# A change to a kernel

A Trainium2 kernel in raw Bass. Each change is traced through the code before it is run; then its result is given, and at the end why.

## The inputs

From the reference program:

~~~python
D_MODEL = 1024
BATCH = 1
SEQ = 256
DEPTH = 1
HEAD_DIM = 64
NSA_HEADS = D_MODEL // (2 * HEAD_DIM)
NSA_KV_GROUPS = max(1, NSA_HEADS // 4)
NSA_HPG = NSA_HEADS // NSA_KV_GROUPS
NSA_CMP_LEN = 32
NSA_CMP_STRIDE = 16
NSA_CMP_HID = 128
NSA_SEL_BLOCK = 64
NSA_SEL_TOP = 16
NSA_WINDOW = 512
NSA_Q_CHUNK = 64
MOBA_HEADS = D_MODEL // (2 * HEAD_DIM)
MOBA_BLOCK = 256
MOBA_TOP = 3
MOBA_Q_CHUNK = 32
N_EXPERTS = 32
TOP_K = 4
D_FF = 1024
SWIGLU_LIMIT = 7.0
SWIGLU_ALPHA = 1.702
MOE_BLOCK = 128
EPS = 1e-6
NEG = -1e30
FORCE_SCORE = 1e4
NSA_W = NSA_HEADS * HEAD_DIM
NSA_KV_W = NSA_KV_GROUPS * HEAD_DIM
MOBA_W = MOBA_HEADS * HEAD_DIM
MIX_W = NSA_W + MOBA_W
IN_WIDTHS = (NSA_W, NSA_KV_W, NSA_KV_W, NSA_KV_W, NSA_KV_W, NSA_KV_W, NSA_KV_W,
             3 * NSA_HEADS, MOBA_W, MOBA_W, MOBA_W)
IN_W = sum(IN_WIDTHS)
_gather_blocks = jax.vmap(jax.vmap(lambda blocks, idx: blocks[idx]))
DEPTH_2 = 2
N_META = 16
N_MIXERS = 2
SB_HEADS = 16
Q_BLOCK = 128
LRU_BLOCKS = 8
def setup_inputs(seed=0):
    out = dict(first_inputs(seed))
    for name, value in second_inputs(seed + 1).items():
        if name != "x":
            out[name + "_2"] = value
    return out
def setup_inputs(seed=0):
    import zlib
    import numpy as np
    out = dict(_drawn_inputs(seed))
    spreads = {}
    factors = {'ada_b': 2.932,
     'ln1_g': 8.0,
     'ln2_g': 4.435,
     'nsa_q_gain': 8.0,
     'nsa_k_gain': 8.0,
     'nsa_cmp_pos': 3.545,
     'moba_q_gain': 8.0,
     'moba_k_gain': 8.0,
     'router_b': 3.46,
     'exp_b1': 8.0,
     'exp_b2': 42.502,
     'norm_mix_2': 3.074,
     'lru_conv_b_2': 49.584,
     'lru_b_rg_2': 200.0,
     'lru_b_ig_2': 163.539,
     'norm_final_2': 23.533,
     'norm_mlp_2': 6.531}
    for name, (base, spread) in spreads.items():
        noise = np.random.default_rng([zlib.crc32(name.encode()), seed]).standard_normal(out[name].shape)
        drawn = base * np.exp(spread * noise) if base else spread * noise
        out[name] = jnp.asarray(drawn.astype(out[name].dtype))
    for name, factor in factors.items():
        out[name] = (out[name] * factor).astype(out[name].dtype)
    return out
~~~

## The kernel

This version passes the check below. Parts that the changes do not touch are left out, as marked.

~~~python
from contextlib import ExitStack
import numpy as np
import concourse.bass as bass
from concourse import mybir
F32 = mybir.dt.float32
BF16 = mybir.dt.bfloat16
I32 = mybir.dt.int32
ALU = mybir.AluOpType
ACT = mybir.ActivationFunctionType
AX = mybir.AxisListType
ds = bass.ds
P = 128
D = 1024
C = D // P
T = 256
META = 16
TT = META + T
DH = 64
# ... lines 19 to 26 left out
FLAT = 30.0
# ... lines 28 to 35 left out
A_LOADS = ([("ada", 0, k) for k in range(4)]
           + [load for c in range(6) for load in (("in", 0, c), ("ada", 1 + c // 4, c % 4))]
           + [("cmp", 0, 0), ("ada", 2, 2), ("ada", 2, 3)] + [("wout", 0, h) for h in range(2)])
A_CMP, A_N = A_LOADS.index(("cmp", 0, 0)), len(A_LOADS)
# ... lines 40 to 48 stand in the diff
PC_C, PC_ADAB, PC_LN1, PC_LN2, PC_CONVW = 0, 8, 56, 64, 72
PC_CONVB, PC_BRG, PC_BIG, PC_LAM, PC_NMIX, PC_NMLP, PC_NFIN, PC_GAIN, PC_POS = 128, 136, 144, 152, 160, 176, 192, 200, 204
PARAM_ROWS = (104, 108)
PARAMS = ([("c", 0, 8), ("ada_b", 8, 48), ("ln1_g", 56, 8), ("ln2_g", 64, 8), ("lru_conv_w_2", 72, 32)],
          [("lru_conv_b_2", 0, 8), ("lru_b_rg_2", 8, 8), ("lru_b_ig_2", 16, 8), ("lru_lambda_2", 24, 8),
           ("norm_mix_2", 32, 16), ("norm_mlp_2", 48, 16), ("norm_final_2", 64, 8),
# ... lines 55 to 61 stand in the diff
    amount, out = [0] * RING, []
    for n, (kind, *_) in enumerate(loads):
        r = (first + n) % RING
        amount[r] += 16 * DMAS_OF.get(kind, 1)
# ... lines 66 to 69 left out
def a_freed(n):
    kind, layer, c = A_LOADS[n]
    return {"ada": ("mod_parts", 4 * layer + c + 1), "in": ("z_done", 2 * (c + 1)),
            "cmp": ("cmp_hidden", 1), "wout": ("wout_done", 4 * (c + 1))}[kind]
def pass_freed(p, part):
    return ("w1_parts", p * 4 + (part + 1)) if part < 4 else ("w2_parts", p * 2 + (part - 3))
def b_freed(n):
    kind, layer, c = B_LOADS[n]
    if kind == "down" and c % 4 < 3:
        return "down_parts", 6 * layer + 3 * (c // 4) + c % 4 + 1
    if kind == "down":
# ... lines 81 to 86 stand in the diff
    return META if norm_number >= 3 else 0
def slope(head):
    return 2.0 ** -(head + 1)
class Chain:
    def __init__(self, eng, sem):
        self.eng, self.sem, self.n, self.base = eng, sem, 0, 0
    def link(self, ins):
        ins.then_inc(self.sem, 1)
        self.n += 1
        self.eng.wait_ge(self.sem, self.base + self.n)
# ... lines 97 to 99 left out
    def take(self, *shape, dt=F32):
        size = int(np.prod(shape))
        words = size if dt in (F32, I32) else (size + 1) // 2
        part = self.arena[:, self.at:self.at + words]
        self.at += words
        assert self.at <= ARENA, self.at
        if dt != F32:
            part = part.bitcast(dt)
        names = "abcd"[:len(shape)]
        if len(shape) > 1:
            part = part.rearrange(f"p ({' '.join(names)}) -> p {' '.join(names)}",
                                  **{n: s for n, s in zip(names[1:], shape[1:])})
        return part
class Memory:
    def __init__(self, nc, ctx):
        def sb(name, shape, dt=F32):
            return ctx.enter_context(nc.sbuf_tensor(name, shape, dt))
        self.ring = sb("ring", [P, RING, SLOT])
        self.xT = sb("xT", [P, C, TT])
        self.hn = sb("hn", [P, C, TT])
# ... lines 120 to 125 left out
        self.ones = sb("ones", [P, P])
# ... lines 127 to 132 left out
        self.ps = ctx.enter_context(nc.psum_tensor("ps", [P, 8, 512], F32))
# ... lines 134 to 148 left out
        self.bias = a.take(4, SCORES)
# ... lines 150 to 162 left out
        self.gates = a.take(2, 24)
# ... lines 164 to 194 left out
        self.lin = a.take(512)
# ... lines 196 to 223 left out
        a = Area(arena)
        self.bq = a.take(C, TT)
        self.bk = a.take(C, 2, TT)
# ... lines 227 to 233 stand in the diff
        self.mones = a.take(P)
        self.bmask = a.take(432, dt=BF16)
        self.identb = a.take(P, dt=BF16)
# ... lines 237 to 240 left out
        self.gx = a.take(C, TT)
        self.g3 = a.take(C, TT)
        self.rec = a.take(C, TT + 4)
        self.u = a.take(C, TT)
        self.r = a.take(C, TT)
        self.ig = a.take(C, TT)
        self.la = a.take(C, TT)
        self.am = a.take(C, TT)
        self.th = a.take(C, TT)
        self.hs = a.take(C, TT)
        self.lamc = a.take(4, C)
        self.out_tok = Area(arena).take(2, D)
    def bank(self, b):
        return self.ps[:, b, :]
# ... lines 255 to 268 left out
a_ready a_turned aT_ready w2_parts y_ready scattered added
acc_turned x2_ready
b_root b_rstd b_squared b_h_ready
# ... lines 272 to 278 stand in the diff
    def __init__(self, nc, ctx):
        self.sem = {name: ctx.enter_context(nc.semaphore(name)) for name in SEMAPHORES}
        self.loaded = [ctx.enter_context(nc.semaphore(f"loaded{s}")) for s in range(RING)]
# ... lines 282 to 285 left out
def program_sync(nc, sp, m, s, a):
    def slot(n):
        return m.ring[:, n, :]
    def source(kind, layer, c):
        if kind == "ada":
            src = a["ada_w"][0, 2 * P * c:2 * P * (c + 1), 2048 * layer:2048 * (layer + 1)]
            return [(slice(0, P), 4096, 2048, src.rearrange("(k p) n -> p k n", p=P))]
        if kind == "in":
            c0, w = IN_CHUNKS[c]
            return [(slice(0, P), 8 * w, w, a["w_in"][0, :, c0:c0 + w].rearrange("(k p) n -> p k n", p=P))]
        if kind == "cmp":
            return [(slice(0, P), 4096, P, a["nsa_cmp_w1"][0].rearrange("v (k p) n -> p (v k) n", p=P))]
        if kind == "wout":
            src = a["w_out"][0].rearrange("(b h i d) n -> b h d i n", b=2, h=2, i=4)
            return [(slice(64 * h, 64 * h + 64), 2048, 512, src[b, h, :, :, 512 * c:512 * c + 512])
                    for h in range(2) for b in range(2)]
        if kind == "gates":
            return [(slice(0, P), 1024, P, a[name][0].rearrange("n i j -> i n j"))
                    for name in ("lru_w_rg_2", "lru_w_ig_2")]
        if kind == "down":
            half, group = c // 4, c % 4
            src = a["mlp_w_down_2"][layer, D * group:D * (group + 1), 512 * half:512 * half + 512]
# ... lines 308 to 313 stand in the diff
        for q, (rows, words, width, src) in enumerate(source(*load_of)):
            at = words * (q % 2)
            dst = m.ring[rows, n, at:at + words].rearrange("p (k n) -> p k n", n=width)
            sp.dma_start(dst, src).then_inc(sem, 16)
    def wait_for(signal):
        name, value = signal
        sp.wait_ge(s[name], value)
    sp.wait_ge(s["p0_loaded"], 16 * len(PARAMS[0]))
    for n, load_of in enumerate(A_LOADS):
        if n >= RING:
            wait_for(a_freed(n - RING))
        load(A_AT[n][0], load_of, s.loaded[A_AT[n][0]])
    def load_part(part, expert):
        if part < 4:
# ... lines 328 to 330 left out
            sp.dma_start(m.ring[:, r, :].rearrange("p (k n) -> p k n", n=2 * FF), src).then_inc(s.loaded[r], 16)
        else:
            src = a["exp_w2"][0, ds(expert, 1), 512 * (part - 4):512 * (part - 3), :]
            src = src.rearrange("e (k p) n -> p (e k) n", p=P)
            sp.dma_start(m.w2[:, part - 4, :].rearrange("p (k n) -> p k n", n=D),
                         src).then_inc(s.w2_loaded[part - 4], 16)
    for part in range(PASS_LOADS):
        if part < 4:
            wait_for(a_freed(A_N + part - RING))
        elif part == 4:
            sp.wait_ge(s["x1_ready"], C)
        load_part(part, 0)
    sp.wait_ge(s["routed"], 1)
    passes = sp.value_load(m.passes[0:1, 0:1], min_val=EXPERTS, max_val=MAX_PASSES)
    with sp.Fori(0, passes - 1) as p:
        expert = sp.value_load(m.table[0:1, 1, ds(p + 1, 1)], min_val=0, max_val=EXPERTS - 1)
# ... lines 347 to 349 left out
    sp.wait_ge(s["w1_parts"], passes * 4)
    for n, load_of in enumerate(B_LOADS):
        if n >= RING:
            wait_for(b_freed(n - RING))
        load(B_AT[n][0], load_of, s.b_loaded[B_AT[n][0]])
def program_gpsimd(nc, pool, m, s, a):
    g = nc.gpsimd
    chain = Chain(pool, s["pool_chain"])
    link = chain.link
    link(g.memset(m.ident[:], 0.0))
    link(g.affine_select(out=m.ident[:], in_=m.ident[:], pattern=[[-1, P]], compare_op=ALU.not_equal,
                         fill=1.0, base=0, channel_multiplier=1))
    link(g.memset(m.ones[:], 1.0))
# ... lines 363 to 371 left out
    link(g.affine_select(out=m.dist[:, 0:P], in_=m.dist[:, 0:P], pattern=[[-1, P]], compare_op=ALU.is_ge,
                         fill=FAR, base=0, channel_multiplier=1))
    link(g.affine_select(out=m.dist[:, P:384], in_=m.dist[:, P:384], pattern=[[-1, 2 * P]],
                         compare_op=ALU.is_ge, fill=FAR, base=P, channel_multiplier=1))
    link(g.iota(m.cdist, pattern=[[P, 2], [-16, 16]], base=-15, channel_multiplier=1,
                allow_small_or_imprecise_dtypes=True))
    link(g.tensor_scalar(m.cdist, m.cdist, -0.5, None, ALU.add))
    link(g.affine_select(out=m.cdist, in_=m.cdist, pattern=[[P, 2], [-16, 16]], compare_op=ALU.is_ge,
                         fill=FAR, base=-31, channel_multiplier=1))
    link(g.memset(m.cmask, 1.0))
    link(g.affine_select(out=m.cmask, in_=m.cmask, pattern=[[P, 2], [0, 8], [-16, 16]],
                         compare_op=ALU.is_ge, fill=0.0, base=-31, channel_multiplier=1))
    for i in range(4):
        for h in range(2):
# ... lines 386 to 388 left out
            link(g.tensor_scalar(m.bias[:, i, 256 * h:256 * h + 256], m.dist[:, P:384], -sl, None, ALU.mult))
            link(g.tensor_scalar(m.bias[:, i, 512 + P * h:512 + P * h + P], m.dist[:, 0:P], -sl, None, ALU.mult))
# ... lines 391 to 409 left out
    link(g.affine_select(out=m.upper, in_=m.upper, pattern=[[1, P]], compare_op=ALU.is_gt, fill=0.0,
                         base=0, channel_multiplier=-1))
    link(g.iota(m.slots.rearrange("p (d n) -> p d n", d=2), pattern=[[0, 2], [1, CAP]], base=0,
                channel_multiplier=0, allow_small_or_imprecise_dtypes=True))
    link(g.iota(m.rowno, pattern=[[0, 1]], base=0, channel_multiplier=1,
                allow_small_or_imprecise_dtypes=True))
# ... lines 416 to 419 left out
        link(g.affine_select(out=part, in_=part, pattern=[[-1, EXPERTS]], compare_op=ALU.is_equal,
                             fill=0.0, base=0, channel_multiplier=1))
# ... lines 422 to 432 left out
    for q in (1, 2):
        for r in range(q, 3):
            rows = slice(32 * r, 32 * r + 32)
# ... lines 436 to 440 left out
    link(g.affine_select(out=m.lower, in_=m.lower, pattern=[[-1, P]], compare_op=ALU.is_ge, fill=0.0,
                         base=0, channel_multiplier=1))
    link(g.memset(m.mones, -1.0))
    link(g.memset(m.identb, 0.0))
    link(g.affine_select(out=m.identb, in_=m.identb, pattern=[[-1, P]], compare_op=ALU.not_equal,
                         fill=1.0, base=0, channel_multiplier=1))
    link(g.memset(m.bmask, 0.0))
    for at, n in ((0, TT), (TT, TT - P), (2 * TT - P, META)):
        part = m.bmask[:, at:at + n]
        link(g.affine_select(out=part, in_=part, pattern=[[1, n]], compare_op=ALU.is_gt, fill=NEG,
                             base=0, channel_multiplier=-1))
# ... lines 452 to 461 stand in the diff
    return (0, u // 2, u % 2) if u < 8 else (1, u - 8, None)
def program_tensor(nc, pe, m, s, a):
    mm, turn = nc.tensor.matmul, nc.tensor.transpose
    ident = m.ident[:]
    bank = m.bank
# ... lines 467 to 487 left out
    def sum_squares(signal, base, out, lo, per):
        for c in range(C):
            if c % per == 0:
                pe.wait_ge(s[signal], base + c // per + 1)
            last = mm(out, m.ones[:], m.sq[:, c, lo:TT], start=(c == 0), stop=(c == C - 1))
        last.then_inc(s["norm_summed"], 1)
    sum_squares("squared", 0, bank(7)[:, 0:T], META, 2)
    def modulation_part(group, k):
        w = a_slot(A_LOADS.index(("ada", group, k))).rearrange("p (k n) -> p k n", n=2048)
        for kk in range(2):
            for r in range(4):
                last = mm(bank(MOD_BANK[group])[32 * r:32 * r + 32, :], m.condR[:, 2 * k + kk, :],
# ... lines 500 to 517 left out
    for c in range(C):
        last = turn(bank(4)[:, META * c:META * c + META], m.meta_tok[0:META, P * c:P * c + P],
                    ident[0:META, 0:META])
# ... lines 521 to 540 left out
    def turned_pairs(b, at, i0):
        for i in (i0, i0 + 1):
            for t in range(2):
                col = 256 * (i - i0) + P * t
                last = turn(bank(b)[:, col:col + P], m.z[:, t, at + P * i:at + P * i + P], ident)
        last.then_inc(s["turned"], 1)
    def turned_twice(b, kv):
        for g in range(2):
            for t in range(2):
                col = 256 * g + P * t
# ... lines 551 to 589 left out
        last = mm(bank(2)[0:64, 64 * v:64 * v + 64], m.hidT[:, 64 * v:64 * v + 64], m.cw2[:, v, :],
                  start=True, stop=True)
# ... lines 592 to 703 left out
        last = turn(bank(4)[:, P + P * t:P + P * t + P], m.wtile[:, t, :], ident)
# ... lines 705 to 707 left out
    mm(bank(5)[0:1, 2 * P:3 * P], m.column[:, 1:2], ident, start=True, stop=True).then_inc(s["plan_turned"], 1)
# ... lines 709 to 715 left out
    def gather():
        for t in range(2):
            for h in range(2):
                last = mm(bank(0)[64 * h:64 * h + 64, :], m.sel[:, t, :],
# ... lines 720 to 725 left out
    def scatter(p):
        pe.wait_ge(s["y_ready"], p)
        pe.wait_ge(s["selz_ready"], p)
        for n in range(4):
            t, h = n // 2, n % 2
            pe.wait_ge(s["added"], p * 4 + (n + 3))
            mm(bank(6 + n % 2), m.selz[:, h, P * t:P * t + P], m.y, start=True,
# ... lines 733 to 740 left out
    with pe.Fori(0, passes) as p:
        pe.wait_ge(s["hTe_ready"], p + 1)
        pe.wait_ge(s["u_read"], p)
        for part in range(2):
            for h in range(2):
                mm(bank(2 + part)[64 * h:64 * h + 64, :], m.hot,
                   m.b1parts[:, part, 512 * h:512 * h + 512], start=True, stop=False)
        for kk in range(4):
# ... lines 749 to 751 left out
            for k in (2 * kk, 2 * kk + 1):
                lhs = m.hTe[:, k % 4, 64 * (k // 4):64 * (k // 4) + 64]
                for part in range(2):
                    for h in range(2):
                        at = FF * part + 512 * h
                        last = mm(bank(2 + part)[64 * h:64 * h + 64, :], lhs,
# ... lines 758 to 774 left out
        for half in range(2):
            pe.wait_ge(s.w2_loaded[half], p * 16 + 16)
            w = m.w2[:, half, :].rearrange("p (k n) -> p k n", n=D)
            for q in range(4):
                for h in range(2):
                    last = mm(bank(5)[64 * h:64 * h + 64, :], m.aT[:, q, 64 * half:64 * half + 64],
                              w[:, q, 512 * h:512 * h + 512], start=(half == 0 and q == 0),
                              stop=(half == 1 and q == 3))
            last.then_inc(s["w2_parts"], 1)
    scatter(passes)
    pe.wait_ge(s["added"], passes * 4 + 8)
    for n in range(C):
# ... lines 787 to 798 stand in the diff
    def norm(number):
        pe.wait_ge(s["b_squared"], C * (number + 1))
        lo = first_token(number)
# ... lines 802 to 811 stand in the diff
    for n in range(6):
        t, h = n // 2, n % 2
        rows = min(P, TT - P * t)
        for q in range(4):
            last = turn(bank(n)[0:rows, P * q:P * q + P], m.bv[:, 4 * h + q, P * t:P * t + rows], ident)
        last.then_inc(s["v_turned"], 1)
# ... lines 818 to 824 stand in the diff
            mm(out[:, TT:416], m.bk[:, i, h, P:2 * P], m.bq[:, i, P:TT], start=False, stop=False,
               skip_group_check=True)
            last = mm(out[0:META, 416:432], m.bk[:, i, h, 2 * P:TT], m.bq[:, i, 2 * P:TT],
                      start=False, stop=False, skip_group_check=True)
# ... lines 829 to 835 stand in the diff
            last = mm(out[:, 400:416], m.mones, sp[:, 416:432], start=False, stop=True,
# ... lines 837 to 843 stand in the diff
                last = mm(out[64 * h:64 * h + 64, q0:TT], v, m.w[:, i % 2, h, at:at + TT - q0],
# ... lines 845 to 870 stand in the diff
        for half in range(2):
            for group in range(4):
                w = b_slot(l_down + 4 * half + group)
                for q in range(4):
                    for k in range(C):
                        f = C * group + k
                        if half == 0 and q == 0:
                            pe.wait_ge(s["mlp_ready"], 32 * layer + f + 1)
                        last = mm(bank(4 * half + q)[:, lo:TT], w[:, k, P * q:P * q + P], m.mlp[:, f, lo:TT],
                                  start=(f == 0), stop=(f == 31))
                    if group == 3:
                        last.then_inc(s["chunk_done"], 1)
                if group < 3:
# ... lines 884 to 909 stand in the diff
    for n in range(4):
        t, c0 = n // 2, 4 * (n % 2)
        for c in range(c0, c0 + 4):
            last = turn(bank(n)[:, P * (c - c0):P * (c - c0) + P],
                        m.hn[:, c, META + P * t:META + P * t + P], ident)
        last.then_inc(s["final_turned"], 1)
GELU_A, GELU_B = 0.044715, 0.7978845608028654
def program_scalar(nc, act, m, s, a):
    f = nc.scalar.activation
    bank = m.bank
    def copy(dst, src, name, scale=1.0):
        f(dst, src, ACT.Copy, scale=scale).then_inc(s[name], 1)
# ... lines 922 to 935 left out
    act.dma_start(m.meta_tok[0:META, :], a["meta_tokens_2"]).then_inc(s["meta_loaded"], 16)
# ... lines 937 to 940 left out
    f(m.sig, m.prm[:, PC_C:PC_C + C], ACT.Sigmoid).then_inc(s["sig_ready"], 1)
    for b in range(4):
        act.wait_ge(s["x_turned"], b + 1)
        copy(m.xT[:, 2 * b:2 * b + 2, META:TT], bank(1 + b).rearrange("p (c t) -> p c t", c=2), "x_placed")
    for b in range(4):
        act.wait_ge(s["x_placed"], b + 1)
        xs = m.xT[:, 2 * b:2 * b + 2, META:TT]
        f(m.sq[:, 2 * b:2 * b + 2, META:TT], xs, ACT.Square).then_inc(s["squared"], 1)
    act.wait_ge(s["norm_summed"], 1)
    f(m.root[:, 0:T], bank(7)[:, 0:T], ACT.Sqrt, bias=m.eps[:], scale=1.0 / D).then_inc(s["root_ready"], 1)
    for v in range(12):
# ... lines 952 to 954 left out
        dst, src = m.z[:, t, c0:c0 + w], bank(v % 4)[:, 0:w]
        if c in (0, 3, 4):
            dst = dst.rearrange("p (i h d) -> p i h d", h=2, i=4)
            src = src.rearrange("p (h i d) -> p i h d", h=2, i=4)
        copy(dst, src, "z_copied")
        if t == 1 and c in HEAD_NORMS:
            _, heads, s0 = HEAD_NORMS[c]
            act.wait_ge(s["heads_ssq"], c + 1)
            f(m.hroot[:, :, s0:s0 + heads], m.ss[:, :, s0:s0 + heads], ACT.Sqrt, bias=m.eps[:],
              scale=1.0 / DH).then_inc(s["heads_root"], 1)
    act.wait_ge(s["z_copied"], 6)
    f(m.gates, m.z[:, :, Z_G:Z_G + 24], ACT.Sigmoid).then_inc(s["gates_ready"], 1)
    def queries(n, b, q, i0, gain):
        act.wait_ge(s["turned"], n + 1)
        f(m.qT[:, q, i0:i0 + 2, :], bank(b).rearrange("p (i t) -> p i t", i=2), ACT.Copy,
          scale=gain).then_inc(s["turned_act"], 1)
# ... lines 971 to 973 left out
    for h in range(2):
        rows = slice(64 * h, 64 * h + 64)
        last = f(m.kA[rows, h, :, :], bank(2)[rows, :].rearrange("p (b t) -> p b t", b=2), ACT.Copy,
                 scale=m.prm[rows, PC_GAIN + 1:PC_GAIN + 2])
# ... lines 978 to 981 left out
    for h in range(2):
        rows = slice(64 * h, 64 * h + 64)
        last = f(m.kM[rows, 2:4, h, :], bank(0)[rows, :].rearrange("p (i t) -> p i t", i=2), ACT.Copy,
                 scale=m.prm[rows, PC_GAIN + 3:PC_GAIN + 4])
    last.then_inc(s["turned_act"], 1)
    act.wait_ge(s["cmp_tanh_in"], 1)
    f(m.hid2, m.hid2, ACT.Tanh, scale=GELU_B).then_inc(s["cmp_tanh"], 1)
    act.wait_ge(s["cmp_kroot_in"], 1)
    f(m.cstat[0:64, 1:2], m.cstat[0:64, 0:1], ACT.Sqrt, bias=m.eps[0:64, :],
      scale=1.0 / DH).then_inc(s["cmp_kroot"], 1)
    act.wait_ge(s["cmp_exp_in"], 1)
    f(m.ce, m.cs, ACT.Exp).then_inc(s["cmp_exp"], 1)
    for u in range(UNITS + 4):
        if u < UNITS:
# ... lines 996 to 999 left out
            for q, (at, n) in enumerate(((0, 256), (256, 256), (512, P), (640, P))):
                last = f(pr[:, at:at + n], sc[:, at:at + n], ACT.Exp, bias=m.nmax[:, u % 3, q:q + 1],
# ... lines 1002 to 1022 left out
    for c in range(C):
        act.wait_ge(s["x1_ready"], c + 1)
        f(m.sq[:, c, META:TT], m.xT[:, c, META:TT], ACT.Square).then_inc(s["x1_squared"], 1)
    act.wait_ge(s["norm_summed"], 2)
    f(m.root[:, 0:T], bank(7)[:, 0:T], ACT.Sqrt, bias=m.eps[:], scale=1.0 / D).then_inc(s["root_ready"], 1)
    for t in range(2):
        act.wait_ge(s["top_ready"], t + 1)
        f(m.ew[:, t, :], m.padded[:, t, 0:EXPERTS], ACT.Exp, bias=m.nbig[:, t:t + 1]).then_inc(s["gate_exp"], 1)
# ... lines 1031 to 1036 left out
    nc.scalar.preload_act_table(ACT.Sigmoid)
    with act.Fori(0, passes) as p:
        act.wait_ge(s["g_ready"], p + 1)
        f(m.sg, m.g, ACT.Sigmoid, scale=1.702).then_inc(s["sg_ready"], 1)
# ... lines 1041 to 1049 left out
    def norm(number, waits):
        lo = first_token(number)
        for c in range(C):
            act.wait_ge(s[waits[0]], waits[1] + c + 1)
            f(m.sq[:, c, lo:TT], m.xT[:, c, lo:TT], ACT.Square).then_inc(s["b_squared"], 1)
        act.wait_ge(s["norm_summed"], 3 + number)
        f(m.root[:, lo:TT], bank(7)[:, lo:TT], ACT.Sqrt, bias=m.eps[:], scale=1.0 / D).then_inc(s["b_root"], 1)
# ... lines 1057 to 1074 stand in the diff
        for n in range(32):
            act.wait_ge(s["chunk_done"], n_up + n + 1)
            if 32 * layer + n >= 8:
                act.wait_ge(s["mlp_ready"], 32 * layer + n - 7)
            f(m.relu[:, n % 8, lo:TT], bank(n % 8)[:, lo:TT], ACT.Relu).then_inc(s["chunk_act"], 1)
    relus(0, N_UP0)
    norm(2, ("chunk_dve", 32))
    act.wait_ge(s["lam_in"], 1)
# ... lines 1083 to 1100 stand in the diff
    for n in (1, 3):
        act.wait_ge(s["final_turned"], n + 1)
        copy(m.out_tok[:, n // 2, 512:D], bank(n), "out_ready_act")
def program_vector(nc, dve, m, s, a):
    v = nc.vector
    bank = m.bank
    chain = Chain(dve, s["dve_chain"])
    link = chain.link
    def col(at, n=1):
        return m.prm[:, at:at + n]
# ... lines 1111 to 1114 left out
    link(v.tensor_tensor(m.cond, col(PC_C, C), m.sig, ALU.mult))
    v.tensor_copy(m.condR, m.cond.unsqueeze(2).to_broadcast([P, C, 32])).then_inc(s["cond_ready"], 1)
    def modulation(group):
# ... lines 1118 to 1123 left out
        dst = m.modT[:, 16 * group:16 * group + 16].rearrange("p (r q) -> p r q", r=4)
        bias = col(PC_ADAB + 16 * group, 16).rearrange("p (r q) -> p r q", r=4)
        v.tensor_tensor(dst, src, bias, ALU.add).then_inc(s["mod_ready"], 1)
        dve.wait_ge(s["mod_ready"], group + 1)
    def modulated_norm(number, gain, scale, shift):
        link(v.scalar_tensor_tensor(m.affine[:], m.modT[:, scale:scale + C], 1.0, col(gain, C), ALU.add, ALU.mult))
        dve.wait_ge(s["root_ready"], number)
        link(v.reciprocal(m.rstd[:, 0:T], m.root[:, 0:T]))
        first = chain.n
        for c in range(C):
            v.scalar_tensor_tensor(m.hn[:, c, META:TT], m.xT[:, c, META:TT], m.affine[:, c:c + 1],
                                   m.rstd[:, 0:T], ALU.mult, ALU.mult).then_inc(s["dve_chain"], 1)
        chain.n += C
        for c in range(C):
            dve.wait_ge(s["dve_chain"], first + c + 1)
            v.tensor_scalar(m.hn[:, c, META:TT], m.hn[:, c, META:TT], m.modT[:, shift + c:shift + c + 1],
                            None, ALU.add).then_inc(s["h_ready"], 1)
# ... lines 1141 to 1145 left out
    v.tensor_copy(m.xT[:, :, 0:META], bank(4)[:, 0:P].rearrange("p (c t) -> p c t", c=C)).then_inc(s["meta_placed"], 1)
    dve.wait_ge(s["prm_ready"], 2)
    v.tensor_scalar(m.gain8, col(PC_GAIN, 4), DH ** -0.5, None, ALU.mult).then_inc(s["cond_ready"], 1)
    for c, (at, heads, s0) in HEAD_NORMS.items():
# ... lines 1150 to 1153 left out
        v.tensor_reduce(ss, m.zsq[:, :, 0:w].rearrange("p t (h d) -> p t h d", d=DH), AX.X,
                        ALU.add).then_inc(s["heads_ssq"], 1)
# ... lines 1156 to 1166 left out
    def blocks(kv, b, n):
        dve.wait_ge(s["turned"], n + 1)
        dve.wait_ge(s["doubled"], 1)
        for g in range(2):
            for l in range(2):
                rows = slice(64 * l, 64 * l + 64)
# ... lines 1173 to 1184 left out
        last = v.tensor_scalar(m.kM[rows, 0:2, h, :], bank(3)[rows, :].rearrange("p (i t) -> p i t", i=2),
                               m.prm[rows, PC_GAIN + 3:PC_GAIN + 4], None, ALU.mult)
# ... lines 1187 to 1203 left out
    v.tensor_reduce(m.cstat[0:64, 0:1], m.hid2[0:64, 0:64], AX.X, ALU.add).then_inc(s["cmp_kroot_in"], 1)
# ... lines 1205 to 1212 left out
        last = v.tensor_scalar(m.kcz[rows, h, 0:15], bank(2)[rows, 256 + 32 * h:256 + 32 * h + 15],
                               m.prm[rows, PC_GAIN + 1:PC_GAIN + 2], None, ALU.mult)
# ... lines 1215 to 1233 left out
    for u in range(UNITS + 2):
        if u < UNITS:
# ... lines 1236 to 1241 left out
            v.tensor_tensor(sc, m.ps[:, b:b + 2, :].rearrange("p b n -> p (b n)")[:, 0:SCORES],
                            m.bias[:, i, :], ALU.add).then_inc(s["biased"], 1)
# ... lines 1244 to 1269 left out
    for n in range(C):
        dve.wait_ge(s["wout_done"], n + 1)
        xs = m.xT[:, n, META:TT]
        v.scalar_tensor_tensor(xs, bank(n % 4)[:, 0:T], m.modT[:, M_G1 + n:M_G1 + n + 1], xs, ALU.mult,
                               ALU.add).then_inc(s["x1_ready"], 1)
# ... lines 1275 to 1289 left out
        last = v.tensor_scalar(m.wtile[:, t, 0:EXPERTS], m.ew[:, t, :], m.gsum[:, t:t + 1], None, ALU.mult)
# ... lines 1291 to 1320 left out
    v.tensor_reduce(m.column[:, 1:2], code, AX.X, ALU.add).then_inc(s["planned"], 1)
# ... lines 1322 to 1338 left out
    def add(p):
        for n in range(4):
# ... lines 1341 to 1344 left out
            v.tensor_tensor(part, bank(6 + n % 2), part, ALU.add).then_inc(s["added"], 1)
# ... lines 1346 to 1350 left out
    with dve.Fori(0, passes) as p:
# ... lines 1352 to 1360 left out
        v.tensor_scalar(m.lin, bank(3), 7.0, -7.0, ALU.min, ALU.max).then_inc(s["u_read"], 1)
        dve.wait_ge(s["u_read"], p + 1)
        v.scalar_tensor_tensor(m.act, m.lin, 1.0, m.g, ALU.add, ALU.mult).then_inc(s["dve_chain2"], 1)
# ... lines 1364 to 1366 left out
        add(p)
        dve.wait_ge(s["he_turned"], p + 2)
        turned_gather()
    add(passes)
    for n in range(C):
        dve.wait_ge(s["acc_turned"], n + 1)
        xs = m.xT[:, n, META:TT]
        v.scalar_tensor_tensor(xs, bank(n)[:, 0:T], m.modT[:, M_G2 + n:M_G2 + n + 1], xs, ALU.mult,
                               ALU.add).then_inc(s["x2_ready"], 1)
    def norm(number, gain):
        dve.wait_ge(s["b_root"], number + 1)
        lo = first_token(number)
        v.reciprocal(m.rstd[:, lo:TT], m.root[:, lo:TT]).then_inc(s["b_rstd"], 1)
        dve.wait_ge(s["b_rstd"], number + 1)
        for c in range(C):
            v.scalar_tensor_tensor(m.hn[:, c, lo:TT], m.xT[:, c, lo:TT], col(gain + c), m.rstd[:, lo:TT], ALU.mult,
                                   ALU.mult).then_inc(s["b_h_ready"], 1)
    def residual(n0, done, lo=0):
        for n in range(C):
            dve.wait_ge(s["chunk_done"], n0 + n + 1)
            v.tensor_tensor(m.xT[:, n, lo:TT], bank(n)[:, lo:TT], m.xT[:, n, lo:TT], ALU.add).then_inc(s["chunk_dve"], 1)
        dve.wait_ge(s["chunk_dve"], done + C)
    norm(0, PC_NMIX)
    for n in range(24):
        dve.wait_ge(s["chunk_done"], n + 1)
# ... lines 1392 to 1396 left out
        elif n < 16:
            for h in range(2):
                rows = slice(64 * h, 64 * h + 64)
# ... lines 1400 to 1402 left out
        last.then_inc(s["chunk_dve"], 1)
    for n in range(6):
        t, h = n // 2, n % 2
        rows = min(P, TT - P * t)
# ... lines 1407 to 1431 stand in the diff
        norm(number, PC_NMLP + C * layer)
        for n in range(32):
            dve.wait_ge(s["chunk_act"], 32 * layer + n + 1)
            r = m.relu[:, n % 8, lo:TT]
            v.tensor_tensor(m.mlp[:, n, lo:TT], r, r, ALU.mult).then_inc(s["mlp_ready"], 1)
        residual(n_down, done, lo)
    mlp(0, 1, N_DOWN0, 32)
    lam = col(PC_LAM, C)
    link(v.tensor_scalar(m.lamc[:, 1, :], lam, -1.0, 0.0, ALU.mult, ALU.max))
    v.scalar_tensor_tensor(m.lamc[:, 0, :], lam, -1.0, lam, ALU.mult, ALU.max).then_inc(s["lam_in"], 1)
    link(v.memset(m.rec[:, :, 0:3], 0.0))
    dve.wait_ge(s["lam_out"], 1)
# ... lines 1444 to 1464 stand in the diff
    dve.wait_ge(s["r_ready"], 16)
    link(v.tensor_tensor(m.ig, m.ig, m.u, ALU.mult))
# ... lines 1467 to 1480 stand in the diff
    for n in (0, 2):
        dve.wait_ge(s["final_turned"], n + 1)
        v.tensor_copy(m.out_tok[:, n // 2, 0:512], bank(n)).then_inc(s["out_ready_dve"], 1)
# ... lines 1484 to 1489 left out
def build(nc, a, out):
    with ExitStack() as ctx:
# ... lines 1492 to 1495 left out
        def _(sp):
            program_sync(nc, sp, m, s, a)
            for t in range(2):
                sp.wait_ge(s["out_ready_dve"], t + 1)
                sp.wait_ge(s["out_ready_act"], t + 1)
                sp.dma_start(out[0, P * t:P * t + P, :], m.out_tok[:, t, :]).then_inc(s["out_stored"], 16)
            sp.wait_ge(s["out_stored"], 32)
# ... lines 1503 to 1514 left out
def kernel(**inputs):
# ... lines 1516 to 1519 left out
    for name in INPUTS:
        value = np.ascontiguousarray(inputs[name])
        arrays[f"in_{name}"] = value
        aps[name] = nc.dram_tensor(f"in_{name}", value.shape, mybir.dt.from_np(value.dtype),
                                   kind="ExternalInput").ap()
    out = nc.dram_tensor("out", (1, T, D), F32, kind="ExternalOutput").ap()
# ... lines 1526 to 1528 left out
~~~

## The check

Each version is built for the chip and then run in the instruction-level simulator with its race detector on. The run must end, and the outputs must be finite and agree with the reference within bounds. A version can fail by a data race, a semaphore race, a deadlock, NaN or inf, wrong values, a read of memory that it has not written, or a refusal by the build. The simulator fills memory that was never written with NaN and refuses most reads of bytes that still belong to an earlier tile.

## Change 1, to the kernel above

~~~diff
--- before.py
+++ after.py
@@ -40,9 +40,9 @@
 MOD_BANK = (6, 7, 6)
 B_LOADS = ([("qkv", 0, c) for c in range(6)] + [("wo", 0, c) for c in range(2)]
            + [("up", 0, c) for c in range(8)] + [("down", 0, c) for c in range(8)]
-           + [("lin", 0, c) for c in range(4)] + [("gates", 0, 0)] + [("lout", 0, c) for c in range(2)]
+           + [("lin", 0, c) for c in range(3)] + [("gates", 0, 0), ("lin", 0, 3)] + [("lout", 0, c) for c in range(2)]
            + [("up", 1, c) for c in range(8)] + [("down", 1, c) for c in range(8)])
-B_QKV, B_WO, B_UP0, B_DOWN0, B_LIN, B_GATES, B_LOUT, B_UP1, B_DOWN1 = 0, 6, 8, 16, 24, 28, 29, 31, 39
+B_QKV, B_WO, B_UP0, B_DOWN0, B_LIN, B_GATES, B_LIN3, B_LOUT, B_UP1, B_DOWN1 = 0, 6, 8, 16, 24, 27, 28, 29, 31, 39
 DMAS_OF = {"wout": 4, "gates": 2}
 PASS_LOADS = 6
 MAX_PASSES = EXPERTS + T * TOP_K // CAP - 1
@@ -55,7 +55,7 @@
            ("nsa_cmp_pos", 76, 32)])
 GAINS = ("nsa_q_gain", "nsa_k_gain", "moba_q_gain", "moba_k_gain")
 M_SH1, M_SC1, M_G1, M_SH2, M_SC2, M_G2 = 0, 8, 16, 24, 32, 40
-N_QKV, N_WO, N_UP0, N_DOWN0, N_LIN, N_GATE, N_LOUT, N_UP1, N_DOWN1 = 0, 24, 32, 64, 72, 88, 104, 112, 144
+N_QKV, N_WO, N_UP0, N_DOWN0, N_LIN, N_GATE, N_LIN3, N_LOUT, N_UP1, N_DOWN1 = 0, 24, 32, 64, 72, 84, 100, 104, 112, 144
 UNITS = 12
 SCORES = 768
 def slot_amounts(loads, first):
@@ -81,6 +81,8 @@
         return "chunk_done", (N_DOWN0, N_DOWN1)[layer] + 4 * (c // 4 + 1)
     if kind == "gates":
         return "chunk_done", N_GATE + 16
+    if kind == "lin" and c == 3:
+        return "chunk_done", N_LIN3 + 4
     first = {"qkv": N_QKV, "wo": N_WO, "lin": N_LIN, "lout": N_LOUT, "up": (N_UP0, N_UP1)[layer]}[kind]
     return "chunk_done", first + 4 * (c + 1)
 def first_token(norm_number):
@@ -227,7 +229,7 @@
         self.bv = a.take(C, TT)
         self.vtok = a.take(3, D)
         self.bO = a.take(C, TT)
-        self.za = a.take(2, 2, 432)
+        self.za = a.take(3, 2, 432)
         self.sp = a.take(2, 2, 432)
         self.w = a.take(2, 2, 432)
         self.lower = a.take(P)
@@ -272,7 +274,7 @@
 chunk_done down_parts chunk_dve chunk_act v_turned v_placed b_consts
 b_scored b_clamped b_exp b_ln b_sp b_summed b_w b_o_done b_o_copied
 relu_ready mlp_ready
-gate_tanh_in gate_tanh u_ready r_ready lam_in lam_out a_in a_exp mult_in mult_root lru_y
+gate_tanh_in gate_tanh_in2 gate_tanh u_ready r_ready lam_in lam_out a_in a_exp mult_in mult_root lru_y
 final_ready final_turned out_ready_dve out_ready_act out_stored
 """.split()
 class Signals:
@@ -308,6 +310,8 @@
         else:
             name = {"qkv": "sb_w_qkv_2", "wo": "sb_w_o_2", "lin": "lru_w_in_2", "lout": "lru_w_out_2",
                     "up": "mlp_w_up_2"}[kind]
+            if kind == "lin":
+                c = (c + 2) % 4
             src = a[name][layer, :, 512 * c:512 * c + 512]
         return [(slice(0, P), 4096, 512, src.rearrange("(k p) n -> p k n", p=P))]
     def load(n, load_of, sem):
@@ -452,10 +456,11 @@
     link(g.memset(m.bk, 0.0))
     link(g.memset(m.vtok[:, 2, :], 0.0))
     g.memset(m.za[:, 0, 0, 0:1], 0.0).then_inc(s["b_consts"], 1)
-    pool.wait_ge(s["chunk_dve"], 48)
-    link(g.tensor_tensor(m.g3, m.gx, m.gx, ALU.mult))
-    link(g.tensor_scalar(m.g3, m.g3, GELU_A, 1.0, ALU.mult, ALU.add))
-    g.tensor_tensor(m.g3, m.g3, m.gx, ALU.mult).then_inc(s["gate_tanh_in"], 1)
+    pool.wait_ge(s["chunk_dve"], 52)
+    x, x3 = m.gx[:, 0:4, :], m.g3[:, 0:4, :]
+    link(g.tensor_tensor(x3, x, x, ALU.mult))
+    link(g.tensor_scalar(x3, x3, GELU_A, 1.0, ALU.mult, ALU.add))
+    g.tensor_tensor(x3, x3, x, ALU.mult).then_inc(s["gate_tanh_in"], 1)
 def probs_of(m, u):
     return m.probs0 if u % 3 == 0 else m.probs12[:, u % 3 - 1, :]
 def unit_of(u):
@@ -787,12 +792,14 @@
         for t in range(2):
             last = turn(bank(n)[:, P * t:P * t + P], m.acc[:, t, P * n:P * n + P], ident)
         last.then_inc(s["acc_turned"], 1)
-    def dense(n0, load, act, lo=0, waits=None):
+    def dense(n0, load, act, lo=0, waits=None, made=None):
         w = b_slot(load)
         for q in range(4):
             if waits:
                 waits(q)
             for k in range(C):
+                if made and q == 0:
+                    pe.wait_ge(s[made[0]], made[1] + k + 1)
                 last = mm(bank((n0 + q) % 8)[:, lo:TT], w[:, k, P * q:P * q + P], act[:, k, lo:TT],
                           start=(k == 0), stop=(k == C - 1))
             last.then_inc(s["chunk_done"], 1)
@@ -802,10 +809,9 @@
         sum_squares("b_squared", C * number, bank(7)[:, lo:TT], lo, 1)
     pe.wait_ge(s["x2_ready"], C)
     norm(0)
-    pe.wait_ge(s["b_h_ready"], C)
     pe.wait_ge(s["b_rstd"], 1)
     for c in range(6):
-        dense(N_QKV + 4 * c, B_QKV + c, m.hn,
+        dense(N_QKV + 4 * c, B_QKV + c, m.hn, made=("b_h_ready", 0) if c == 0 else None,
               waits=(lambda q, c=c: pe.wait_ge(s["chunk_dve"], 4 * c + q - 7)) if c >= 2 else None)
     pe.wait_ge(s["b_consts"], 1)
     pe.wait_ge(s["chunk_dve"], 24)
@@ -818,7 +824,7 @@
     pe.wait_ge(s["v_placed"], 6)
     def b_score(i):
         for h in range(2):
-            out = bank(2 * (i % 2) + h)
+            out = bank(2 * (i % 3) + h)
             mm(out[:, 0:432], m.identb, m.bmask, start=True, stop=False, skip_group_check=True)
             mm(out[:, 0:TT], m.bk[:, i, h, 0:P], m.bq[:, i, :], start=False, stop=False,
                skip_group_check=True)
@@ -829,7 +835,7 @@
         last.then_inc(s["b_scored"], 1)
     def b_accumulate(i):
         for h in range(2):
-            out, sp = bank(2 * (i % 2) + h), m.sp[:, i % 2, h, :]
+            out, sp = bank(2 * (i % 3) + h), m.sp[:, i % 2, h, :]
             mm(out[:, 0:432], m.lower, sp, start=False, stop=False, skip_group_check=True)
             mm(out[:, P:TT], m.mones, sp[:, TT:416], start=False, stop=False, skip_group_check=True)
             mm(out[:, 256:TT], m.mones, sp[:, 416:432], start=False, stop=False, skip_group_check=True)
@@ -837,7 +843,7 @@
                       skip_group_check=True)
         last.then_inc(s["b_summed"], 1)
     def b_weigh(i):
-        out = bank(4 + i % 2)
+        out = bank(6 + i % 2)
         for part, (q0, at) in enumerate(((0, 0), (P, TT), (2 * P, 416))):
             for h in range(2):
                 v = m.vtok[:, part, P * i + DH * h:P * i + DH * h + DH]
@@ -845,26 +851,26 @@
                           start=(part == 0), stop=(part == 2))
         last.then_inc(s["b_o_done"], 1)
     b_score(0)
-    for i in range(8):
-        if i < 7:
-            if i >= 1:
-                pe.wait_ge(s["b_w"], i)
-            b_score(i + 1)
-        pe.wait_ge(s["b_sp"], i + 1)
-        b_accumulate(i)
-        pe.wait_ge(s["b_w"], i + 1)
-        if i >= 2:
-            pe.wait_ge(s["b_o_copied"], i - 1)
-        b_weigh(i)
+    b_score(1)
+    for i in range(9):
+        if i < 8:
+            pe.wait_ge(s["b_sp"], i + 1)
+            b_accumulate(i)
+        if i >= 1:
+            pe.wait_ge(s["b_w"], i)
+            if i >= 3:
+                pe.wait_ge(s["b_o_copied"], i - 2)
+            b_weigh(i - 1)
+        if i + 2 < 8:
+            b_score(i + 2)
     pe.wait_ge(s["b_o_copied"], 8)
     for c in range(2):
         dense(N_WO + 4 * c, B_WO + c, m.bO)
     def mlp(layer, n_up, n_down, l_up, l_down, norm_number, relu_before):
         lo = first_token(norm_number)
         norm(norm_number)
-        pe.wait_ge(s["b_h_ready"], C * (norm_number + 1))
         for c in range(8):
-            dense(n_up + 4 * c, l_up + c, m.hn, lo=lo,
+            dense(n_up + 4 * c, l_up + c, m.hn, lo=lo, made=("b_h_ready", C * norm_number) if c == 0 else None,
                   waits=(lambda q, c=c: pe.wait_ge(s["chunk_act"], relu_before + 4 * c + q - 7))
                   if c >= 2 else None)
         pe.wait_ge(s["chunk_act"], relu_before + 32)
@@ -884,26 +890,25 @@
                     last.then_inc(s["down_parts"], 1)
     mlp(0, N_UP0, N_DOWN0, B_UP0, B_DOWN0, 1, 0)
     norm(2)
-    pe.wait_ge(s["b_h_ready"], 3 * C)
-    for c in range(4):
-        dense(N_LIN + 4 * c, B_LIN + c, m.hn,
-              waits=(lambda q, c=c: pe.wait_ge(s["chunk_dve"], 40 + 4 * c + q - 7)) if c >= 2 else None)
+    for c in range(3):
+        dense(N_LIN + 4 * c, B_LIN + c, m.hn, made=("b_h_ready", 2 * C) if c == 0 else None,
+              waits=(lambda q: pe.wait_ge(s["chunk_dve"], 40 + q + 1)) if c == 2 else None)
     r, amount = B_AT[B_GATES]
     pe.wait_ge(s.b_loaded[r], amount)
-    pe.wait_ge(s["chunk_dve"], 56)
+    pe.wait_ge(s["u_ready"], C)
+    pe.wait_ge(s["chunk_dve"], 52)
     gates = m.ring[:, r, 0:2048].rearrange("p (g n j) -> p g n j", g=2, n=8)
     for g in range(2):
         for n in range(8):
-            if g == 0:
-                pe.wait_ge(s["u_ready"], n + 1)
-            else:
+            if g == 1:
                 pe.wait_ge(s["r_ready"], n + 1)
-            mm(bank(n)[:, 0:TT], gates[:, g, n, :], m.u[:, n, :], start=True,
+            mm(bank((N_GATE + n) % 8)[:, 0:TT], gates[:, g, n, :], m.u[:, n, :], start=True,
                stop=True).then_inc(s["chunk_done"], 1)
+    dense(N_LIN3, B_LIN3, m.hn, waits=lambda q: pe.wait_ge(s["r_ready"], 8 + q + 1))
     pe.wait_ge(s["r_ready"], 16)
-    pe.wait_ge(s["lru_y"], C)
+    pe.wait_ge(s["chunk_dve"], 56)
     for c in range(2):
-        dense(N_LOUT + 4 * c, B_LOUT + c, m.hn, lo=META)
+        dense(N_LOUT + 4 * c, B_LOUT + c, m.hn, lo=META, made=("lru_y", 0) if c == 0 else None)
     mlp(1, N_UP1, N_DOWN1, B_UP1, B_DOWN1, 3, 32)
     norm(4)
     pe.wait_ge(s["b_h_ready"], 5 * C)
@@ -1057,18 +1062,19 @@
     norm(0, ("x2_ready", 0))
     def soft(i):
         act.wait_ge(s["b_clamped"], i + 1)
-        f(m.za[:, i % 2], m.za[:, i % 2], ACT.Exp).then_inc(s["b_exp"], 1)
+        f(m.za[:, i % 3], m.za[:, i % 3], ACT.Exp).then_inc(s["b_exp"], 1)
         act.wait_ge(s["b_exp"], i + 1)
-        f(m.za[:, i % 2], m.za[:, i % 2], ACT.Ln, bias=m.ones[:, 0:1]).then_inc(s["b_ln"], 1)
+        f(m.za[:, i % 3], m.za[:, i % 3], ACT.Ln, bias=m.ones[:, 0:1]).then_inc(s["b_ln"], 1)
     soft(0)
+    soft(1)
     for i in range(8):
-        if i < 7:
-            soft(i + 1)
         act.wait_ge(s["b_summed"], i + 1)
         if i >= 2:
             act.wait_ge(s["b_o_done"], i - 1)
-        q = 2 * (i % 2)
+        q = 2 * (i % 3)
         f(m.w[:, i % 2], m.ps[:, q:q + 2, 0:432], ACT.Exp).then_inc(s["b_w"], 1)
+        if i + 2 < 8:
+            soft(i + 2)
     norm(1, ("chunk_dve", 24))
     def relus(layer, n_up):
         lo = first_token(1 + 2 * layer)
@@ -1083,18 +1089,22 @@
     f(m.lamc[:, 0, :], m.lamc[:, 0, :], ACT.Exp, scale=-1.0).then_inc(s["act_chain"], 1)
     act.wait_ge(s["act_chain"], 1)
     f(m.lamc[:, 0, :], m.lamc[:, 0, :], ACT.Ln, bias=m.ones[:, 0:1]).then_inc(s["lam_out"], 1)
-    act.wait_ge(s["gate_tanh_in"], 1)
-    f(m.g3, m.g3, ACT.Tanh, scale=GELU_B).then_inc(s["gate_tanh"], 1)
+    def gate_tanh(h):
+        act.wait_ge(s[("gate_tanh_in", "gate_tanh_in2")[h]], 1)
+        x3 = m.g3[:, 4 * h:4 * h + 4, :]
+        f(x3, x3, ACT.Tanh, scale=GELU_B).then_inc(s["gate_tanh"], 1)
     for g in range(2):
         for n in range(C):
             act.wait_ge(s["chunk_done"], N_GATE + 8 * g + n + 1)
-            f((m.r, m.ig)[g][:, n, :], bank(n)[:, 0:TT], ACT.Sigmoid,
+            f((m.r, m.ig)[g][:, n, :], bank((N_GATE + n) % 8)[:, 0:TT], ACT.Sigmoid,
               bias=m.prm[:, (PC_BRG, PC_BIG)[g] + n:(PC_BRG, PC_BIG)[g] + n + 1]).then_inc(s["r_ready"], 1)
     act.wait_ge(s["a_in"], C)
     f(m.am, m.la, ACT.Exp).then_inc(s["a_exp"], 1)
     f(m.th, m.la, ACT.Tanh).then_inc(s["a_exp"], 1)
+    gate_tanh(0)
     act.wait_ge(s["mult_in"], 1)
     f(m.th, m.th, ACT.Sqrt, scale=-1.0).then_inc(s["mult_root"], 1)
+    gate_tanh(1)
     norm(3, ("chunk_dve", 56))
     relus(1, N_UP1)
     norm(4, ("chunk_dve", 64))
@@ -1407,25 +1417,27 @@
         dve.wait_ge(s["v_turned"], n + 1)
         v.tensor_copy(m.vtok[0:rows, t, 512 * h:512 * h + 512], bank(n)[0:rows, :]).then_inc(s["v_placed"], 1)
     def clamped(i):
-        q = 2 * (i % 2)
+        q = 2 * (i % 3)
         dve.wait_ge(s["b_scored"], i + 1)
-        if i >= 2:
-            dve.wait_ge(s["b_sp"], i - 1)
-        v.tensor_scalar(m.za[:, i % 2], m.ps[:, q:q + 2, 0:432], FLAT, None, ALU.min).then_inc(s["b_clamped"], 1)
+        if i >= 3:
+            dve.wait_ge(s["b_sp"], i - 2)
+        v.tensor_scalar(m.za[:, i % 3], m.ps[:, q:q + 2, 0:432], FLAT, None, ALU.min).then_inc(s["b_clamped"], 1)
+    def head_output(i):
+        dve.wait_ge(s["b_o_done"], i + 1)
+        v.tensor_copy(m.bO[:, i, :], bank(6 + i % 2)[:, 0:TT]).then_inc(s["b_o_copied"], 1)
     clamped(0)
+    clamped(1)
     for i in range(8):
-        if i < 7:
-            clamped(i + 1)
-        q = 2 * (i % 2)
+        q = 2 * (i % 3)
         dve.wait_ge(s["b_ln"], i + 1)
         if i >= 2:
             dve.wait_ge(s["b_summed"], i - 1)
-        v.tensor_tensor(m.sp[:, i % 2], m.ps[:, q:q + 2, 0:432], m.za[:, i % 2], ALU.max).then_inc(s["b_sp"], 1)
+        v.tensor_tensor(m.sp[:, i % 2], m.ps[:, q:q + 2, 0:432], m.za[:, i % 3], ALU.max).then_inc(s["b_sp"], 1)
         if i >= 1:
-            dve.wait_ge(s["b_o_done"], i)
-            v.tensor_copy(m.bO[:, i - 1, :], bank(4 + (i - 1) % 2)[:, 0:TT]).then_inc(s["b_o_copied"], 1)
-    dve.wait_ge(s["b_o_done"], 8)
-    v.tensor_copy(m.bO[:, 7, :], bank(5)[:, 0:TT]).then_inc(s["b_o_copied"], 1)
+            head_output(i - 1)
+        if i + 2 < 8:
+            clamped(i + 2)
+    head_output(7)
     residual(N_WO, 24)
     def mlp(layer, number, n_down, done):
         lo = first_token(number)
@@ -1444,21 +1456,23 @@
     link(v.tensor_tensor(m.lamc[:, 2, :], m.lamc[:, 0, :], m.lamc[:, 1, :], ALU.add))
     link(v.tensor_scalar(m.lamc[:, 3, :], m.lamc[:, 2, :], -8.0, None, ALU.mult))
     norm(2, PC_NMIX + C)
-    for n in range(16):
-        dve.wait_ge(s["chunk_done"], N_LIN + n + 1)
-        dst = m.gx[:, n, :] if n < 8 else m.rec[:, n - 8, 3:3 + TT]
-        v.tensor_copy(dst, bank(n % 8)[:, 0:TT]).then_inc(s["chunk_dve"], 1)
-        if n >= 8:
-            c = n - 8
-            dve.wait_ge(s["chunk_dve"], 40 + n + 1)
-            un = m.u[:, c, :]
-            link(v.tensor_scalar(un, m.rec[:, c, 0:TT], col(PC_CONVW + c), col(PC_CONVB + c), ALU.mult, ALU.add))
-            for q in range(1, 4):
-                last = v.scalar_tensor_tensor(un, m.rec[:, c, q:q + TT], col(PC_CONVW + C * q + c), un,
-                                              ALU.mult, ALU.add)
-                if q < 3:
-                    link(last)
-            last.then_inc(s["u_ready"], 1)
+    def gate_input(n, number):
+        dve.wait_ge(s["chunk_done"], number + 1)
+        v.tensor_copy(m.gx[:, n, :], bank(number % 8)[:, 0:TT]).then_inc(s["chunk_dve"], 1)
+    for c in range(C):
+        dve.wait_ge(s["chunk_done"], N_LIN + c + 1)
+        v.tensor_copy(m.rec[:, c, 3:3 + TT], bank(c)[:, 0:TT]).then_inc(s["chunk_dve"], 1)
+        dve.wait_ge(s["chunk_dve"], 40 + c + 1)
+        un = m.u[:, c, :]
+        link(v.tensor_scalar(un, m.rec[:, c, 0:TT], col(PC_CONVW + c), col(PC_CONVB + c), ALU.mult, ALU.add))
+        for q in range(1, 4):
+            last = v.scalar_tensor_tensor(un, m.rec[:, c, q:q + TT], col(PC_CONVW + C * q + c), un,
+                                          ALU.mult, ALU.add)
+            if q < 3:
+                link(last)
+        last.then_inc(s["u_ready"], 1)
+    for n in range(4):
+        gate_input(n, N_LIN + C + n)
     for c in range(C):
         dve.wait_ge(s["r_ready"], c + 1)
         v.tensor_scalar(m.la[:, c, :], m.r[:, c, :], m.lamc[:, 3, c:c + 1], None, ALU.mult).then_inc(s["a_in"], 1)
@@ -1467,14 +1481,23 @@
     dve.wait_ge(s["a_exp"], 2)
     link(v.tensor_tensor(m.r, m.am, m.am, ALU.mult))
     v.scalar_tensor_tensor(m.th, m.r, 1.0, m.th, ALU.add, ALU.mult).then_inc(s["mult_in"], 1)
-    dve.wait_ge(s["gate_tanh"], 1)
-    link(v.scalar_tensor_tensor(m.g3, m.g3, 1.0, m.gx, ALU.add, ALU.mult))
+    for n in range(4):
+        gate_input(4 + n, N_LIN3 + n)
+    dve.wait_ge(s["chunk_dve"], 56)
+    x, x3 = m.gx[:, 4:8, :], m.g3[:, 4:8, :]
+    link(v.tensor_tensor(x3, x, x, ALU.mult))
+    link(v.tensor_scalar(x3, x3, GELU_A, 1.0, ALU.mult, ALU.add))
+    v.tensor_tensor(x3, x3, x, ALU.mult).then_inc(s["gate_tanh_in2"], 1)
     dve.wait_ge(s["mult_root"], 1)
     link(v.tensor_tensor(m.ig, m.ig, m.th, ALU.mult))
-    for c in range(C):
-        link(v.tensor_tensor_scan(m.hs[:, c, :], m.am[:, c, :], m.ig[:, c, :], 0.0, ALU.mult, ALU.add))
-        v.scalar_tensor_tensor(m.hn[:, c, :], m.hs[:, c, :], 0.5, m.g3[:, c, :], ALU.mult,
-                               ALU.mult).then_inc(s["lru_y"], 1)
+    for h in range(2):
+        dve.wait_ge(s["gate_tanh"], h + 1)
+        half = slice(4 * h, 4 * h + 4)
+        link(v.scalar_tensor_tensor(m.g3[:, half, :], m.g3[:, half, :], 1.0, m.gx[:, half, :], ALU.add, ALU.mult))
+        for c in range(4 * h, 4 * h + 4):
+            link(v.tensor_tensor_scan(m.hs[:, c, :], m.am[:, c, :], m.ig[:, c, :], 0.0, ALU.mult, ALU.add))
+            v.scalar_tensor_tensor(m.hn[:, c, :], m.hs[:, c, :], 0.5, m.g3[:, c, :], ALU.mult,
+                                   ALU.mult).then_inc(s["lru_y"], 1)
     residual(N_LOUT, 56, META)
     mlp(1, 3, N_DOWN1, 64)
     norm(4, PC_NFIN)
~~~

### Trace

1. Hunks in order.
 - B_LOADS/B_*: gates become load 27 and the fourth lin load becomes 28.
 - N_*: N_GATE 84, N_LIN3 100. `b_freed` gains a lin 3 case.
 - `za` grows from two to three slots. Semaphore `gate_tanh_in2` is added.
 - Source of lin: `c = (c + 2) % 4`.
 - Pool: GELU input on gx/g3[0:4], after chunk_dve 52.
 - PE: `dense` gains `made`. Attention uses score banks 0-5 and output banks 6-7, with a new schedule. The lin, gates, lin3 and lout order changes.
 - ACT: `soft` runs two units ahead, tanh is split in two, and the gate banks shift.
 - DVE: the clamp runs two ahead, rec columns come first, and gx, GELU and the scan are split in halves.

2. Load numbering. qkv 0-5, wo 6-7, up 8-15, down 16-23, lin 24-26, gates 27, lin3 28, lout 29-30, up 31-38, down 39-46. This matches the new constants. chunk_done: lin 72-83, gates 84-99, lin3 100-103, lout 104-111. Release values: lin 76, 80, 84; gates 100; lin3 104, each reached by the last matmul that reads the slot. `B_AT` comes from the list itself, and gates keep two DMAs. The numbers agree.

3. Does the rotation put the right columns in the right buffer? Loads c=0,1 now fetch columns 1024-2047, which the old code sent to `m.rec` as n=8..15; c=2 fetches 0-511 (gx 0-3) and c=3 fetches 512-1023 (gx 4-7). DVE takes `N_LIN + c` into rec, `N_LIN + C + n` into gx 0-3, and `N_LIN3 + n` into gx 4-7. `b_freed` still sees the unrotated c, so its counts hold.

4. Space for `za`. It grows by 864 words. The visible attention area sums to 2176+4352+2176+3072+2176+2592+1728+1728+128+128+216+64 = 20536 words. The LRU buffers alone take 9*2176 + 2208 + 32 = 21824 words of an area, and they fit. ARENA therefore admits the larger za if the attention area holds only what is printed from `a = Area(arena)` on. The lines after `identb` and the ARENA constant are left out; the printed sums leave room. The buffers behind za move up. The pool wait before they are first written is left out too, so that overlay is not checked further.

5. Attention score banks. `bank(2 * (i % 3) + h)`: unit 0 uses 0-1, unit 1 uses 2-3, unit 2 uses 4-5, unit 3 uses 0-1. Can `b_score(3)` overwrite unit 0 too early? It is issued at i=1 after `pe.wait_ge(s["b_w"], i)`, and b_w 1 means ACT has finished reading unit 0. ACT waited b_summed 1, which followed b_sp 1, so DVE's reads are over as well. At i=5, `b_score(7)` reuses unit 4's pair after b_w 5. `b_score(2)` at i=0 takes banks 4-5, whose V transposes were copied by v_placed 6. No reader is left on any of them.

6. Output banks and rings.
 - Banks 6-7: `b_weigh(2)` at i=3 reuses bank 6 after b_o_copied 1; `b_weigh(7)` at i=8 needs b_o_copied 6, which is unit 5 in bank 7. The first use follows chunk_dve 24.
 - `sp[i%2]`: DVE waits b_summed i-1, so unit i-2 has been read.
 - `w[i%2]`: ACT waits b_o_done i-1, covering unit i-2.
 - `za[i%3]`: clamped(3) waits b_sp 1, so its last reader has finished; ACT's soft(0) ended before that through b_ln.

7. Can the three engines block each other?
 - i=0: PE scores 0 and 1 and waits b_sp 1. DVE clamps 0 and 1, waits b_ln 1 and posts b_sp 1, then waits b_scored 3. PE accumulates 0 and scores 2, which frees DVE. ACT writes w(0), and soft(2) receives b_clamped 3.
 - i=1: DVE posts b_sp 2 and waits b_o_done 1. PE accumulates 1, has b_w 1, weighs 0 and scores 3.
 - i=4: DVE needs b_ln 5 (soft(4) ran at ACT i=2) and b_summed 3, posts b_sp 5, and gets b_o_done 4 after PE's weigh(3).
 - End: PE i=7 weighs 6; i=8 waits b_w 8 and weighs 7; `head_output(7)` follows. Every wait has a producer that runs ahead of it.
 Then wo waits b_o_copied 8. b_w 8 has been met, so banks 0-7 are all free.

8. `made` in place of the full b_h_ready wait. With q=0 PE waits for column k before matmul k; for q≥1 all eight have been waited. Bases: norm 0 → 0, norm 1 → 8, norm 2 → 16, norm 3 → 24, and lru_y → 0. Could an early write hit bank 7 while ACT reads it for the root? Chunk 0 writes banks 0-3 only, and chunk 1 comes after all eight columns, which depend on rstd and so on the root. Older readers of banks 0-3 finished before the squares, or before x2_ready C.

9. LRU PSUM banks. Lin c=2 reuses banks 0-3 with chunk_dve 40+q+1, matching rec copies 41..44. Gates use (84+n)%8: n=0..3 → 4-7, n=4..7 → 0-3. chunk_dve 52 covers rec 4-7 (45-48) and gx 0-3 (49-52), so all eight are read. Gate g=1 waits r_ready n+1 for its own bank. Lin3 (100%8=4) uses banks 4-7 after r_ready 9..12, the readers of g=1 n=0..3. Lout uses 0-3 after r_ready 16 and 4-7 after chunk_dve 56. ACT and DVE compute the same modulo. No two engines meet on a bank.

10. `m.hn` is now read later, by lin3, and DVE also writes it for lru_y. Can the write come first? DVE's `gate_input(4 + n, N_LIN3 + n)` waits chunk_done 101..104 before the scan. The Trainium skill says MATMULs start and complete in program order, so 104 means lin3 has finished reading hn. The write is ordered after it.

11. Halves of gx and g3. Pool reads gx 0-3 after chunk_dve 52 and chains its steps; ACT follows gate_tanh_in. DVE writes g3[4:8] after `dve.wait_ge(s["chunk_dve"], 56)`, links the steps, and raises gate_tanh_in2. Then `dve.wait_ge(s["gate_tanh"], h + 1)` guards each half. The two gate_tanh increments both come from ACT, whose queue the skill calls strict FIFO, so 1 means half 0. All operands are in SBUF and the operations are the old ones, so the Pool instructions are legal.

12. Deadlock in the LRU part. DVE places rec and gx 0-3; PE then runs gates, ACT r/ig, DVE la and a_in, ACT exp and tanh, and gate_tanh(0) with Pool's signal. DVE posts mult_in before taking lin3, and lin3 needs only r_ready 12 from ACT. gate_tanh_in2 is posted before DVE waits mult_root, and mult_root needs only mult_in and, ahead of it on ACT, gate_tanh(0) with Pool's signal. No cycle. chunk_dve: 40+8+4+4 = 56 matches `residual(N_LOUT, 56, META)` and the norm(3) base.

13. Weighing. The riskiest new access is the lru_y write into `m.hn` while lin3 still has to read it; the lin3 chunk_done waits in `gate_input` close it. The next is three-way score-bank reuse, closed by the b_w wait. The hidden arena lines leave a small doubt. No fault was found, so the forecast is a pass.

Verdict before the run: it passes the check (chance of passing: 89 in 100).

### Result

The version passed the check.

## Why change 1 passed

A near version failed with a semaphore race:

~~~text
SemaphoreRace: DVE (I-2268) increments semaphore 229:gate_tanh_in from 1 to 2 and is not ordered after Activation (I-1048)'s wait for it >= 1, which can be met by Pool (I-515) (incremented it to 1) and also by this update: on hardware the wait may pass after either.
~~~

From that version to this one:

~~~diff
--- before.py
+++ after.py
@@ -275,5 +275,5 @@
 b_scored b_clamped b_exp b_ln b_sp b_summed b_w b_o_done b_o_copied
 relu_ready mlp_ready
-gate_tanh_in gate_tanh u_ready r_ready lam_in lam_out a_in a_exp mult_in mult_root lru_y
+gate_tanh_in gate_tanh_in2 gate_tanh u_ready r_ready lam_in lam_out a_in a_exp mult_in mult_root lru_y
 final_ready final_turned out_ready_dve out_ready_act out_stored
 """.split()
@@ -1091,5 +1091,5 @@
     f(m.lamc[:, 0, :], m.lamc[:, 0, :], ACT.Ln, bias=m.ones[:, 0:1]).then_inc(s["lam_out"], 1)
     def gate_tanh(h):
-        act.wait_ge(s["gate_tanh_in"], h + 1)
+        act.wait_ge(s[("gate_tanh_in", "gate_tanh_in2")[h]], 1)
         x3 = m.g3[:, 4 * h:4 * h + 4, :]
         f(x3, x3, ACT.Tanh, scale=GELU_B).then_inc(s["gate_tanh"], 1)
@@ -1488,5 +1488,5 @@
     link(v.tensor_tensor(x3, x, x, ALU.mult))
     link(v.tensor_scalar(x3, x3, GELU_A, 1.0, ALU.mult, ALU.add))
-    v.tensor_tensor(x3, x3, x, ALU.mult).then_inc(s["gate_tanh_in"], 1)
+    v.tensor_tensor(x3, x3, x, ALU.mult).then_inc(s["gate_tanh_in2"], 1)
     dve.wait_ge(s["mult_root"], 1)
     link(v.tensor_tensor(m.ig, m.ig, m.th, ALU.mult))
~~~

The likeliest break was the split GELU input, which now has two producers. Pool finishes `g3` 0-3 and DVE finishes `g3` 4-7, and ACT takes the tanh of each half. The passing code gives each producer its own semaphore: Pool increments `gate_tanh_in`, DVE ends with `.then_inc(s["gate_tanh_in2"], 1)`, and ACT waits `act.wait_ge(s[("gate_tanh_in", "gate_tanh_in2")[h]], 1)`.

The near version had DVE increment `gate_tanh_in` as well, with ACT waiting for `h + 1`. The message names I-2268 on DVE, I-515 on Pool and I-1048 on ACT: the wait for at least 1 can be met by either increment. In the code, DVE waits `a_exp` 2 before that increment, and ACT posts `a_exp` before it reaches `gate_tanh(0)`; nothing makes DVE wait until ACT has passed that wait or until Pool has made its increment. Had DVE come first, ACT could have read `g3` 0-3 before Pool finished (not run).

The deciding rule is behind the message: an increment that can meet a wait meant for another producer must be ordered after that wait, or after the increments that the wait counts. The return path needs no second name, since both `gate_tanh` increments come from ACT, which the Trainium skill describes as strict FIFO.

On a chip. No chip run of this version is shown, and a pass in the simulator leaves that open.

The trace in hindsight. The forecast was right. Step 11 decided it, but only in part: it follows `gate_tanh_in` to ACT and has DVE raise `gate_tanh_in2`, without asking what one shared name would allow. It applies the single-producer argument only to `gate_tanh`. Step 4 rested on left-out lines, the ARENA constant and the area starts; the pass settles that the build accepted the space and that the simulator met no race in the overlay. Step 10's doubt about `hn` is closed by the waits for `chunk_done` 101 to 104.

To carry over. When work signalled by one engine is split between two engines, check whether the consumer's wait for the first part can be met by the second engine's increment. Unless that increment is ordered after the wait, or after the first engine's increments that the wait counts, each producer needs its own semaphore if the consumer is to wait for the first part alone.
